# A change to a kernel

A Trainium2 kernel in Tile. Each change is traced through the code before it is run; then its result is given, and at the end why.

## The inputs

From the reference program:

~~~python
D_MODEL = 1024
BATCH = 1
SEQ = 1024
DEPTH = 1
DEC_BATCH = 1
DEC_SEQ = 64
PAST_LEN = 256
CHUNK = 64
N_SB_HEADS = 8
SB_HEAD_DIM = D_MODEL // N_SB_HEADS
D_SB = N_SB_HEADS * SB_HEAD_DIM
SB_BLOCK = 128
N_SG_GROUPS = 4
D_SG = D_MODEL
SG_GROUP_DIM = D_SG // N_SG_GROUPS
SG_CHUNK = 128
N_MEM = 256
N_MEM_HEADS = 4
MEM_HEAD_DIM = D_MODEL // N_MEM_HEADS
D_MEMQ = N_MEM_HEADS * MEM_HEAD_DIM
N_BRANCH = 3
D_FF = -(-8 * D_MODEL // (3 * 256)) * 256
IN_SIZES = (D_SB, D_SB, D_SB, D_SG, D_SG, D_MEMQ)
D_IN = sum(IN_SIZES) + N_BRANCH * D_MODEL
EPS = 1e-6
kernel_name = "stickbreak_gmlp_memory_stream_encoder"
_first_inputs = setup_inputs
_narrow_inputs = setup_inputs
~~~

The reference program's inputs, by name, type and shape:

~~~text
x_prompt: float32 [1, 1024, 1024]
x_sample: float32 [1, 64, 1024]
cache_sb_k: float32 [1, 1, 256, 8, 128]
cache_sb_v: float32 [1, 1, 256, 8, 128]
cache_mem_k: float32 [1, 1, 256, 4, 256]
cache_mem_v: float32 [1, 1, 256, 4, 256]
mem_prompt: float32 [1, 256, 1024]
g_pre_mix: float32 [1, 1024]
w_in: float32 [1, 1024, 9216]
b_gate: float32 [1, 3072]
ln_sg_g: float32 [1, 1024]
ln_sg_b: float32 [1, 1024]
w_spatial: float32 [1, 4, 128, 128]
b_spatial: float32 [1, 4, 128]
g_mem: float32 [1, 1024]
w_mem_kv: float32 [1, 1024, 2048]
w_branch: float32 [1, 3, 1024, 1024]
w_out: float32 [1, 1024, 1024]
g_post_mix: float32 [1, 1024]
g_pre_ffn: float32 [1, 1024]
w_ffn_in: float32 [1, 1024, 5632]
w_ffn_out: float32 [1, 2816, 1024]
g_post_ffn: float32 [1, 1024]
~~~

## The kernel

This version passes the check below. Parts that the changes do not touch are left out, as marked.

~~~python
import math
from contextlib import ExitStack
import concourse.bass as bass
import concourse.tile as tile
from concourse import mybir
from concourse.masks import make_identity
from concourse._compat import with_exitstack
F32 = mybir.dt.float32
F32R = mybir.dt.float32r
AF = mybir.ActivationFunctionType
ALU = mybir.AluOpType
AX = mybir.AxisListType
P = 128
T = 1088
HT = 544
D = 1024
D_FF = 2816
EPS = 1e-6
PAST = 256
# ... lines 20 to 33 left out
OT = 24
SB_GAP = 3
CR_EARLY = 1
# ... lines 37 to 57 left out
class Engine:
    def __init__(self, clocks, name, engine):
        self.clocks, self.name, self.engine = clocks, name, engine
    def __getattr__(self, op):
        fn = getattr(self.engine, op)
        def call(*a, **k):
# ... lines 64 to 66 left out
            if "out" not in k:
                outs.append(rest.pop(0))
# ... lines 69 to 111 left out
    def at(self, *tiles):
        return max([self.wrote.get(x.tensor.name, (0,))[0] for x in tiles], default=0) + self.LATENCY
# ... lines 114 to 124 left out
def encoder_layer(
    ctx: ExitStack,
    tc: tile.TileContext,
    x_prompt, x_sample, cache_sb_k, cache_sb_v, cache_mem_k, cache_mem_v, mem_prompt,
# ... lines 129 to 132 left out
):
    clocks = Clocks()
    clock, at = clocks.t, clocks.at
# ... lines 136 to 139 left out
    arena = ctx.enter_context(tc.tile_pool(name="arena", bufs=1))
# ... lines 141 to 143 left out
    def nm(s):
        cnt[0] += 1
        return f"{s}_{cnt[0]}"
    def A(shape, dt=F32, s="a"):
        return arena.tile(shape, dt, tag="s", name=nm(s), bufs=NSLOT)
    def U(shape, dt=F32, s="u"):
        return arena.tile(shape, dt, tag="u", name=nm(s), bufs=NSMALL)
# ... lines 151 to 162 left out
    def dtile(shape, s):
        return dram.tile(shape, F32, tag=s, name=s)
    def f32(ap):
        return ap.bitcast(F32)
    def f32r(ap):
        return ap.bitcast(F32R)
    def load(dst, src):
        nc.sync.dma_start(dst, src)
    def store(dst, src):
        nc.sync.dma_start(dst, src)
    def act(out, in_, f=AF.Copy, **kw):
        nc.scalar.activation(out, in_, f, **kw)
    def sub(out, a, b):
        nc.vector.tensor_tensor(out, a, b, op=ALU.subtract)
# ... lines 177 to 183 left out
    def split(src, hi, lo):
        n = math.prod(list(src.shape)[1:])
        if src.space == bass.MemoryType.SB and lighter(src, n, DVE_BIAS + 0.07 + 0.00057 * n):
            nc.vector.tensor_copy(hi, src)
        else:
            act(hi, src)
        sub(lo, src, f32(hi))
# ... lines 191 to 200 left out
    nc.vector.memset(mhalf, -0.5)
    cols = keep.tile([P, 80], F32, tag="cols", name="cols")
    c_gmem, c_gpre, c_gffn, c_lng, c_lnb = [cols[:, 8 * i:8 * i + 8] for i in range(5)]
    c_gate = cols[:, 40:64]
    c_gpm, c_gpf = cols[:, 64:72], cols[:, 72:80]
    vlast = keep.tile([P, 8, 9], F32, tag="vlast", name="vlast")
    ones1 = keep.tile([P, 1], F32, tag="ones1", name="ones1")
    nc.vector.memset(ones1, 1.0)
    memk = [dtile([P, 1024], f"memk{h}") for h in range(4)]
    memv = [dtile([P, 1024], f"memv{h}") for h in range(4)]
    mqT = [[dtile([P, T], f"mqT{r}{p}") for p in "hl"] for r in range(8)]
# ... lines 212 to 218 stand in the diff
    gsc = [dtile([P, T], f"gsc{r}") for r in range(24)]
    osc = [dtile([8, P, T], f"osc{i}") for i in range(3)]
    x2sc = dtile([T, D], "x2sc")
    fS = {n: [dtile([P, 512], f"f{n}_{k}") for k in range(11)] for n in ("A11", "A12", "A22", "S1", "S2", "S3", "S4")}
    sS = [dtile([P, 11, 64], f"sS{h}") for h in range(2)]
    due = []
    streams = []
    BACK = [BACKLOG_MEM]
    def later(n, fn, src=()):
        due.append((max([clock[e] for e in ("pe", "act", "dve")]) + 2.5 * n if n else at(*src), fn))
    def tick(all_=False):
        t = max(clock[e] for e in ("pe", "act", "dve"))
        i = 0
        while i < len(due):
            if all_ or due[i][0] <= t:
                due.pop(i)[1]()
            else:
                i += 1
    def stream(*stages):
        st = list(stages)
        streams.append(st)
        return st
    def background(gen, gap, gate=lambda: True):
        last = [clock["pe"]]
        def do():
            last[0] = clock["pe"]
            try:
                next(gen)
                return True
            except StopIteration:
                return False
        stream(("pe", lambda: last[0] + gap if gate() else None, do))
    def go(st):
        again = st[0][2]()
        if again is not True:
            st.pop(0)
# ... lines 255 to 257 left out
    def ready(t):
        best, now = None, None
        for st in streams:
            eng, need, _, *rank = st[0]
# ... lines 262 to 287 left out
    def until(cond):
        while not cond():
            st = ready(float("inf"))
            if st is None:
                assert due
                tick(True)
            else:
                go(st)
    def drain():
        until(lambda: not streams)
# ... lines 298 to 316 left out
    def get_wop0():
        for _ in range(2):
# ... lines 319 to 321 left out
    def wop(fn, *rs):
        wops.append(fn)
# ... lines 324 to 328 left out
    def run(n):
        for _ in range(n):
            ws, fn = steps[pos[0]]
            pos[0] += 1
            tiles = [get_wop(w) for w in ws]
            fn(tiles)
            for w in ws:
                wop_t.pop(w, None)
    def raw_load(srcs, nk):
        def f():
            r = A([P, nk, 256], F32, "raw")
            w = 256 // len(srcs)
            for i, s in enumerate(srcs):
                load(r[:, :, i * w:(i + 1) * w], s.rearrange("(k p) m -> p k m", p=P))
            return r
        raws.append(f)
# ... lines 345 to 349 left out
    X = {}
    def x_alloc(name, s):
        n = SUBS[s][1]
        X[name, s] = (A([P, 4, n], F32R, f"Xh{name}{s}"), A([P, 4, n], F32R, f"Xl{name}{s}"))
    PCOL = {"a": (224, 512), "b": (512, 768), "ab": (224, 768)}
    TCOL = {"a": (0, 288), "b": (288, 544), "ab": (0, 544)}
    def strassen_unit(halves, consume, phases=("ab",)):
# ... lines 357 to 362 left out
        def mk(name):
            def f():
# ... lines 365 to 367 left out
                if name == "S2":
                    s["S1"], s["S2"] = U([P, 4, P]), U([P, 4, P])
                    add(s["S1"], blk("21"), blk("22"))
                    sub(s["S2"], s["S1"], blk("11"))
                elif name == "S3":
                    s["S3"] = U([P, 4, P])
                    sub(s["S3"], blk("11"), blk("21"))
                elif name == "S4":
                    s["S4"] = U([P, 4, P])
                    sub(s["S4"], blk("12"), s["S2"])
# ... lines 378 to 380 left out
        def products(subs):
# ... lines 382 to 384 left out
            def product(w, xname, post):
                def f(tiles):
                    wt = tiles[0] if tiles else st.pop("w" + w)
# ... lines 388 to 391 left out
                    for s in subs:
                        c0, c1 = PCOL[s]
                        until(lambda: READY.get((xname, s), 0) >= SUBS[s][1])
                        xh, xl = X[xname, s]
                        fill(at(wt, xh, xl))
                        for k in range(4):
                            mm3(pt[:, c0:c1], wt[:, 0, k, :], wt[:, 1, k, :], xh[:, k, :], xl[:, k, :], k == 0, k == 3)
# ... lines 399 to 402 left out
                steps.append(([mk(w)] if subs == phases[0] else [], f))
            def C(m, t):
                return st["c"][m][:, t * HT + lo_:t * HT + hi_]
            def u():
                return U([P, HT])[:, lo_:hi_]
# ... lines 408 to 410 left out
            def p2(pt):
                if "c" not in st:
                    st["c"] = [A([P, T], F32, "c") for _ in range(2)]
# ... lines 414 to 426 left out
            def p4(pt):
                add(C(1, 0), pt, v["U3"])
                v.clear()
                if subs == phases[-1]:
                    consume(st.pop("c"))
# ... lines 432 to 441 left out
    def xchunk(k, t, s):
        xh, xl = X[f"B{k // 4 + 1}{t + 1}", s]
        return xh[:, k % 4, :], xl[:, k % 4, :]
    def conv_pair(parts, xf, halves, evac, post=None, pre=None):
# ... lines 446 to 451 left out
        for m in range(2):
            ws = [mk(i, m) for i in range(len(parts))]
            K = sum(nk for _, nk in parts)
            def f(tiles, m=m, K=K):
                if pre:
                    pre(m)
                for hi, chunks in enumerate(halves):
# ... lines 459 to 474 left out
                    if post:
                        post(m, hi)
            steps.append((ws, f))
# ... lines 478 to 484 left out
    def segs(i, prompt, sample):
        r = 0
        for t0, n in tile_rows(i):
            a = t0
            while a < t0 + n:
                e = min(t0 + n, 1024) if a < 1024 else t0 + n
                src = prompt[a:e, :] if a < 1024 else sample[a - 1024:e - 1024, :]
                yield src, r, e - a
# ... lines 493 to 496 left out
    def load_tile(i, prompt, sample, s="xt"):
        t = A([P, D], F32, s)[:nrows(i)]
        for src, r, n in segs(i, prompt, sample):
            load(t[r:r + n, :], src)
# ... lines 501 to 527 left out
    def tr4(d):
        src = d["x"]
        n = src.shape[0]
        for h in range(2):
# ... lines 532 to 534 left out
            yield slice(4 * h, 4 * h + 4), pt[:, :, :n]
# ... lines 536 to 548 left out
    READY = {}
    def form_stages(j, get, gcol):
# ... lines 551 to 554 left out
        def put(name, src):
            if (name, s) not in READY:
                x_alloc(name, s)
            hi, lo = X[name, s]
            split(src, hi[:, :, c:c + n], lo[:, :, c:c + n])
            READY[name, s] = READY.get((name, s), 0) + n
# ... lines 561 to 565 left out
        def f0():
            b0 = d["b0"] = (A if n == P else U)([P, 8, n], F32, "bt0")
# ... lines 568 to 570 left out
            else:
                b1 = d["b1"] = U([P, 8, n], F32, "bt1")
# ... lines 573 to 575 left out
        def f1():
            put("B11", d["b0"][:, :4])
            put("B21", d["b0"][:, 4:])
# ... lines 579 to 585 left out
        def f3():
            b11, b21, b12, b22 = v()
            sub(b11, b12, b11)
            t2 = d["t2"] = U([P, 4, n], F32, "t2")
            sub(t2, b22, b11)
            put("T2", t2)
        def f4():
            b11, b21, b12, b22 = v()
            psub(b12, b22, b12)
            sub(b21, b21, d.pop("t2"))
            put("T1", b11)
        def f5():
            b11, b21, b12, b22 = v()
            put("T3", b12)
        def f6():
            b11, b21, b12, b22 = v()
            put("B22", b22)
        def f7():
            put("T4", v()[1])
# ... lines 605 to 607 left out
        return [scale_stage(lambda: get(i0)), ("pe", tile_ready(i0), f0), ("dve", lambda: at(d["b0"]), f1)] + \
            ([scale_stage(lambda: get(2 * j + 1)), ("pe", tile_ready(2 * j + 1), f2)] if j < 4 else []) + \
            [from_b(k + 1, fn) for k, fn in enumerate((f3, f4, f5, f6, f7))]
    MH = {}
    def memkv_pair(h, kv):
        col = kv * D + h * 256
        parts = [([w_mem_kv[0, kh * 512:(kh + 1) * 512, col:col + 256]], 4) for kh in range(2)]
        st = {}
        def evac(m, hi, pt):
            if m == 0:
                st["t"] = U([P, 2, 256], F32, "mkT")
            act(st["t"][:, m, :], pt[:, :256])
            if m == 1:
                stream(("pe", lambda: max(at(st["t"]), psum_free("t")), fin))
        def fin():
# ... lines 623 to 627 left out
            o = U([P, 2, 256], F32, "mko")
            nc.vector.tensor_copy(o, pt)
            dst = mem_v_prompt if kv else mem_k_prompt
            hl = A([P, 2, 2, 256], F32R, "mhl")
            split(o if kv else t, hl[:, 0], hl[:, 1])
            def put():
                store(dst[0, 0, :, h, :].rearrange("(m p) d -> p m d", p=P), o)
                store((memv if kv else memk)[h], f32(hl).rearrange("p s m d -> p (s m d)"))
            later(0, put, (o, hl))
# ... lines 637 to 642 left out
    def win_halves(col):
        return [[w_in[0, kh * 512:(kh + 1) * 512, col:col + 256]] for kh in range(2)]
    def rows_out(dst, f=None):
        def g(p):
            def consume(c):
# ... lines 648 to 650 left out
                for m in range(2):
                    later(0, lambda m=m: store(dst[2 * p + m], c[m]), [c[m]])
            return consume
        return g
    def split_out(dst, c):
        hi = A([P, T], F32R, "rowh")
        act(hi, c)
        sub(c, c, f32(hi))
        later(0, lambda: store(dst[0], f32(hi)), [hi])
        later(0, lambda: store(dst[1], c), [c])
    def q_out(dst):
        def g(p):
            def consume(c):
                for m in range(2):
                    stream(("act", lambda m=m: at(c[m]), lambda m=m: split_out(dst[2 * p + m], c[m])))
            return consume
        return g
    def gates_out(p):
        def consume(c):
# ... lines 670 to 672 left out
            for m in range(2):
                later(0, lambda m=m: store(gsc[2 * p + m], c[m]), [c[m]])
        return consume
    def transposed(c, fin):
        o = A([P, 9, P], F32, "tm")
        def grp(q):
            def g():
                pt = PT()
                blocks = [0, 1, 2, 3] if q == 0 else [4, 5, 6, 7] if q == 1 else [8]
                for i, b in enumerate(blocks):
                    a = b * P if b < 8 else T - P
# ... lines 684 to 689 left out
        stream(*[("pe", lambda: max(at(c), psum_free("t")), grp(q)) for q in range(3)],
               ("sync", lambda: at(o), lambda: fin(o)))
    def tm_store(dst_p, dst_s, h, o):
        store(dst_p[0, 0, :, h, :].rearrange("(j p) d -> p j d", p=P), o[:, :8, :])
        store(dst_s[0, 0, :, h, :], o[64:, 8, :])
# ... lines 695 to 697 left out
                h = 2 * p + m
                def fin(o, h=h, m=m):
                    tm_store(sb_k_prompt, sb_k_sample, h, o)
                    split_out(kT[h], c[m])
                transposed(c[m], fin)
        return consume
    def v_out(p):
        def consume(c):
            for m in range(2):
                h = 2 * p + m
                act(vlast[:, h, :8], c[m][:, :1024].rearrange("p (j q) -> p j q", j=8)[:, :, P - 1])
# ... lines 709 to 718 stand in the diff
        def ld():
# ... lines 720 to 733 stand in the diff
            sub(b[64:, 8, :], b[64:, 8, :], a[64:, 8, :])
        def sp():
            a, b = d["a"], d["b"]
            hi = A([P, 8, P], F32R, "vrh")
            act(hi, b[:, :8, :])
            sub(a[:, :8, :], b[:, :8, :], f32(hi))
            later(0, lambda: store(vS[h][0], f32(hi).rearrange("p j d -> p (j d)")), [hi])
            def put():
                store(v8S[h], b[64:, 8, :])
                store(vS[h][1], a[:, :8, :].rearrange("p j d -> p (j d)"))
                VD["stored"] += 1
            later(0, put, [a, b])
            d.clear()
        stream(("sync", lambda: 0 if VD["n"] == h and 1 in O_READY and pos[0] >= VD["at"] + VD_GAP else None, ld),
               ("dve", lambda: 0 if pos[0] >= d["p"] + VD_LAG else None, df), ("act", lambda: at(d["b"]), sp))
    def vg_out(p):
        def consume(c):
            for m in range(2):
                ct = 2 * p + m
                act(c[m], c[m], AF.Gelu_apprx_tanh)
                def fin(o, ct=ct):
                    store(vgS[:8, :, ct * P:(ct + 1) * P].rearrange("t p d -> p t d"), o[:, :8, :])
                    store(vgS[8, :64, ct * P:(ct + 1) * P], o[64:, 8, :])
                transposed(c[m], fin)
        return consume
    COL = {n: i * D for i, n in enumerate(["q", "k", "v", "u", "sv", "mq", "g"])}
# ... lines 760 to 764 left out
    BR = [2, 1, 0]
    M = {}
    def load_o(b, t, s, gate=lambda: True):
        o0, n = SUBS[s]
        a = t * HT + o0
        for kh in range(2):
            d = {}
            def ld(kh=kh, d=d):
                r = d["r"] = A([P, 4, n], F32, "oraw")
                load(r, osc[b][kh * 4:kh * 4 + 4, :, a:a + n].rearrange("k p n -> p k n"))
            def sp(kh=kh, d=d):
                name = f"B{kh + 1}{t + 1}"
# ... lines 777 to 783 stand in the diff
        a = t * HT
        for s in "ab":
            o0, n = SUBS[s]
            for k2 in range(4):
                if t == 0:
                    XR[s, k2] = (A([P, 2, 2, n], F32R, "Xrh"), A([P, 2, 2, n], F32R, "Xrl"))
                hi, lo = XR[s, k2]
                for k in range(2):
                    split(M["acc"][2 * k2 + k][:, a + o0:a + o0 + n], hi[:, k, t, :], lo[:, k, t, :])
    def branch_pair(bi, b, p):
        parts = [([w_branch[0, b, kh * 512:(kh + 1) * 512, p * 256:p * 256 + 256]], 4) for kh in range(2)]
        def pre(m):
            g = M["g"] = A([P, T], F32, "grow")
            load(g, gsc[b * 8 + 2 * p + m])
        def evac(m, t, pt):
            c = 2 * p + m
            src = pt[:, 224:768]
            if t == 0 and bi == 0:
                M["acc"][c] = A([P, T], F32, "acc")
# ... lines 803 to 809 left out
        def post(m, t):
            if p == 3 and m == 1:
                if bi < 2:
                    for s in "ab":
                        for st in load_o(BR[bi + 1], t, s):
                            stream(*st)
                else:
                    merged_to_x(t)
        def xf(k, t, s):
            until(lambda: READY.get(("o", b, t, s, k // 4)))
# ... lines 820 to 822 left out
    for bi, b in enumerate(BR):
# ... lines 824 to 826 left out
    def post_stages(i, cols_y, rst, res_load, d, gate):
        n = nrows(i)
        def ld():
            d["x"] = res_load()
            d["y"] = cols_y()
        def tr():
            get_y, _ = d.pop("y")
# ... lines 834 to 840 left out
        return [("sync", lambda: 0 if gate() else None, ld),
# ... lines 842 to 844 left out
    def tile_cols(Y, i, c, pad_n=2):
# ... lines 846 to 849 left out
        pad = U([P, 8, 64], F32, "ypad")
        for q, y in enumerate(Y):
            act(pad[:, q * w:(q + 1) * w, :].rearrange("p m (t n) -> p m t n", t=2), y[:, :, :, a:a + 32])
        return lambda m: pad[:, m, :], [pad]
    def row_stats(tiles, sq, c, R):
        v = {}
        def cols_():
            for i in tiles:
# ... lines 858 to 860 left out
                else:
                    p = U([P, 2, 32], F32, "sqpad")
                    act(p, sq[:, :, a:a + 32])
                    v[i] = p.rearrange("p t n -> p (t n)")
        stream(("act", lambda: at(sq), cols_),
               ("pe", lambda: max(at(*v.values()), psum_free("t")), lambda: R.update(row_rms(tiles, v))))
    def row_rms(tiles, v):
        r = sm.tile([P, 5], F32, tag="rst5", name=nm("rst5"))
        t = PT()
        for n, i in enumerate(tiles):
# ... lines 871 to 877 left out
        return {i: r[:nrows(i), n:n + 1] for n, i in enumerate(tiles)}
    def mix_tail(js, Y, sq, c):
        H, R = {}, {}
        tiles = tiles_of(js)
        row_stats(tiles, sq, c, R)
        done = [0]
        for n, i in enumerate(tiles):
# ... lines 885 to 888 left out
            def keep_x2(i=i, d=d):
                def put(o=d["o"]):
                    r = 0
                    for t0, n in tile_rows(i):
                        store(x2sc[t0:t0 + n], o[r:r + n])
                        r += n
                later(0, put, [d["o"]])
# ... lines 896 to 903 left out
            stream(*st, (e1, n1, sq_))
        for j in js:
            stream(*form_stages(j, lambda i, pop=False: H.pop(i) if pop else H.get(i), c_gffn))
    def out_pair(s, c, n, js, p):
        parts = [([w_out[0, kh * 512:(kh + 1) * 512, p * 256:p * 256 + 256]], 4) for kh in range(2)]
        def evac(m_, hi, pt):
# ... lines 910 to 913 left out
            if m % 2 == 0:
                M["Y"].append(A([P, 2, 2, n], F32, "yT"))
# ... lines 916 to 926 left out
        if n > 128:
            def xf(k, t, s_):
                hi, lo = XR[s, k // 2]
                return hi[:, k % 2, t, c:c + n], lo[:, k % 2, t, c:c + n]
            conv_pair(parts, xf, [[(t, s, cols_of(512 * t, 512 * t + n)) for t in range(2)]], evac)
        else:
            def xf(k, t, s_):
                hi, lo = XR[s, k // 2]
                return hi[:, k % 2, :, c:c + n], lo[:, k % 2, :, c:c + n]
# ... lines 936 to 941 left out
    def forms(f, x):
        k = f % 11
        def put(names):
            for n, src in names:
                store(fS[n][k], src)
                STORED.add((n, k))
        def rows():
            put([("A12", x[:, :512]), ("A22", x[:, 512:1024])] if f >= 11 else [("A11", x[:, :512])])
            store(sS[f // 11][:, k], x[:, 1024:])
            STORED.add(f)
        later(0, rows, [x])
# ... lines 953 to 955 left out
        w, d = ROW.pop("x"), {}
        def s12():
            s = d["s"] = A([P, 2, 512], F32, "fsum")
            add(s[:, 0], w[:, 512:1024], x[:, 512:1024])
            sub(s[:, 1], s[:, 0], w[:, :512])
        def s34():
            s = d["t"] = A([P, 2, 512], F32, "fsum")
            sub(s[:, 0], w[:, :512], w[:, 512:1024])
            sub(s[:, 1], x[:, :512], d["s"][:, 1])
        stream(("dve", lambda: at(x), s12), ("sync", lambda: at(d["s"]), lambda: put([("S1", d["s"][:, 0]), ("S2", d["s"][:, 1])])),
               ("dve", lambda: at(d["s"]), s34),
               ("sync", lambda: at(d["t"]), lambda: put([("S3", d["t"][:, 0]), ("S4", d["t"][:, 1])])))
    def ffn_in_unit(f, phases):
        ca, cb = f * P, D_FF + f * P
        halves = [[w_ffn_in[0, kh * 512:(kh + 1) * 512, ca:ca + P], w_ffn_in[0, kh * 512:(kh + 1) * 512, cb:cb + P]]
                  for kh in range(2)]
# ... lines 972 to 982 left out
    def fout_sample_load(p1):
        small = A([P, 2, 3, 2, 64], F32R, "fs")
        for h in range(2):
            d = {}
            def lds(h=h, d=d):
                d["r"] = A([P, NK, 64], F32, "fsr")
                load(d["r"], sS[h])
            def sps(h=h, d=d):
                q = FO["s", h] = (A([P, 8, 2, 64], F32R, "fs"), small[:, h])
                for i, (a, n) in enumerate(((0, 8), (8, 3))):
                    split(d["r"][:, a:a + n], q[i][:, :n, 0], q[i][:, :n, 1])
                d.clear()
            stream(("sync", lambda h=h: 0 if pos[0] >= p1 + FS_GATE[h] and
                    all(f in STORED for f in range(h * NK, h * NK + NK)) else None, lds),
                   ("act", lambda d=d: at(d["r"]), sps))
    def fout_begin():
        sel = FO["sel"] = U([P, 2, 64], F32, "sel")
        for i in range(2):
            add(sel[:, i], ident[:, :64], ident[:, 64:])
    def w_raw(h, m, k):
        def f():
            if (h, k) not in FO:
                FO[h, k] = A([P, 2, 512], F32, "fw")
            load(FO[h, k][:, m], w_ffn_out[0, (h * NK + k) * P:(h * NK + k + 1) * P, m * 512:(m + 1) * 512])
            return FO[h, k][:, m]
        raws.append(f)
        return len(raws) - 1
    def a_raw(name, k):
        def f():
            until(lambda: (name, k) in STORED)
            x = U([P, 512], F32, "fa")
            load(x, fS[name][k])
            return x
        raws.append(f)
        return len(raws) - 1
    def fsplit(src, between=lambda: None):
# ... lines 1019 to 1021 left out
        sub(t[:, 1], src, f32(t[:, 0]))
# ... lines 1023 to 1027 left out
    def w_sum(name, k):
        t, b = FO[0, k], FO[1, k]
        if name == "p5":
            sub(t[:, 1], t[:, 1], t[:, 0])
        elif name == "p6":
            sub(b[:, 1], b[:, 1], t[:, 1])
        elif name == "p7":
            sub(t[:, 0], b[:, 1], t[:, 0])
        else:
            sub(b[:, 0], b[:, 0], b[:, 1])
    SUMS = {}
    for k in range(NK):
        for n, name in ((NK + 2 * k + 1, "p5"), (3 * NK + k, "p6"), (3 * NK + 6 + k, "p7"), (4 * NK + 6 + k, "p4")):
            SUMS.setdefault(n, []).append((name, k))
# ... lines 1042 to 1054 left out
    SAMPLE = {"p1": (0, True, True), "p2": (1, True, True), "p3": (1, True, False), "p5": (0, False, True)}
# ... lines 1056 to 1059 left out
    def fout_sample(name, w, k):
        h, first, last = SAMPLE[name]
# ... lines 1062 to 1064 left out
        for i in range(2):
            nc.tensor.matmul(FO["e"], lhsT=s, rhs=w[:, i], start=first and k == 0 and i == 0,
                             stop=last and k == NK - 1 and i == 1)
        if k == NK - 1 and last:
            e = FO.pop("e")
            if name == "p1":
                FO["y2"] = U([P, 512], F32, "ys")
                act(FO["y2"], e)
            elif name == "p2":
                FO["y1"] = U([P, 512], F32, "ys")
# ... lines 1075 to 1078 left out
    def sample_out():
        def do():
            y = [FO.pop("y1"), FO.pop("y2")]
# ... lines 1082 to 1090 left out
        stream(("pe", lambda: max(at(FO["y1"], FO["y2"]), psum_free("b")), do))
    SQ, RES = {}, {}
    def square(j, m, src):
        n = src.shape[0]
        ss = sm.tile([P, 1], F32, tag="ssf", name=nm("ssf"), bufs=18)[:n]
        act(U([P, 512], F32, "junk")[:n], src, AF.Square, accum_out=ss)
        SQ.setdefault(j, {})[m] = (ss, src)
        if len(SQ[j]) == 2:
# ... lines 1099 to 1102 left out
            def ld():
                x = RES[j] = A([P, D], F32, "x2r")[:n_]
                load(x, x2sc[j * P:j * P + n_])
            def put(m):
                src = SQ[j][m][1]
                x = RES[j][:, m * 512:(m + 1) * 512]
                nc.vector.scalar_tensor_tensor(x, src, SQ[j]["r"], x, op0=ALU.mult, op1=ALU.add)
            def out(m):
                x = RES[j][:, m * 512:(m + 1) * 512]
                store(y_prompt[0][j * P:(j + 1) * P, m * 512:(m + 1) * 512] if j < 8 else
                      y_sample[0][:, m * 512:(m + 1) * 512], x)
            need = ("dve", lambda: max(at(RES[j], SQ[j]["r"]), at(SQ[j][0][1], SQ[j][1][1])))
            st = [x for m in range(2) for x in ((*need, lambda m=m: put(m)),
                                                ("sync", lambda: at(RES[j]), lambda m=m: out(m)))]
            if j in RES:
                stream(*st)
            else:
                stream(("sync", lambda: 0, ld), *st)
    def res_early(j):
        x = RES[j] = A([P, D], F32, "x2r")
        load(x, x2sc[j * P:j * P + P])
    def pair(pt):
        return pt.rearrange("p (i n) -> p i n", i=2)
    def scaled(j0, m, c, make=None):
        g = FO["g"][:, m * 512:(m + 1) * 512]
        for i in range(2):
# ... lines 1129 to 1132 left out
            stream(*st)
    def fout_post(name, jp, pt):
# ... lines 1135 to 1137 left out
        src = pair(pt)
# ... lines 1139 to 1146 left out
        elif name == "p6":
            t, c = FO["p1", jp], FO.pop(("p3", jp))
            add(t, src, t)
            scaled(2 * jp, 0, FO.pop(("C11", jp)))
            scaled(2 * jp, 1, c, lambda i: add(c[:, i], c[:, i], t[:, i]))
        elif name == "p7":
            t, c = FO["p1", jp], FO.pop(("p5", jp))
# ... lines 1154 to 1160 left out
    def fout_step(name, k):
        ws = fout_ops(name, k)
        def f(tiles):
            w, a = tiles
            if name == "p6" and k == 0:
                FO["g"] = A([P, D], F32, "gpf")
                load(FO["g"], g_post_ffn.to_broadcast([P, D]))
# ... lines 1168 to 1177 left out
            if name in SAMPLE:
                until(lambda: ("s", SAMPLE[name][0]) in FO)
                fout_sample(name, w, k)
        steps.append((ws, f))
    def fout_last():
        kept = []
        def first(k, ws):
            def f(tiles):
# ... lines 1186 to 1188 left out
                if k >= LAST_K:
                    kept.append((w, a))
# ... lines 1191 to 1198 left out
            steps.append((ws, f))
        def rest(j):
            def f(tiles):
                pt = FO["pt", j // 2]
                for k, (w, a) in enumerate(kept):
# ... lines 1204 to 1206 left out
            steps.append(([], f))
        for k in range(NK):
            first(k, fout_ops("p4", k))
        for j in range(4):
            steps.append(([], lambda tiles, j=j: res_early(4 + j)))
# ... lines 1212 to 1218 left out
    CR = {}
    def cross_load(h):
        s = CR[h] = {}
        s["k"], s["v"] = A([P, 2, 2, 256], F32, "kv"), A([P, 2, 2, 256], F32, "kv")
        cc = s["cc"] = A([P, 2, 2, 256], F32, "cc")
        s["q"] = [(A([P, T], F32, "mqh"), A([P, T], F32, "mql")) for _ in range(2)]
        load(cc[:, 0], cache_mem_k[0, 0, :, h, :].rearrange("(m p) d -> p m d", p=P))
        load(s["k"].rearrange("p s m d -> p (s m d)"), memk[h])
        for dt in range(2):
            for i in range(2):
                load(s["q"][dt][i], mqT[2 * h + dt][i])
        load(s["v"].rearrange("p s m d -> p (s m d)"), memv[h])
        load(cc[:, 1], cache_mem_v[0, 0, :, h, :].rearrange("(m p) d -> p m d", p=P))
        s["q"] = [(f32r(a), f32r(b)) for a, b in s["q"]]
        s["k"], s["v"] = f32r(s["k"]), f32r(s["v"])
    def cross_prep(h):
        s = CR[h]
        t = PT().rearrange("p (d m) -> p d m", d=2)
        for dt in range(2):
            for m in range(2):
# ... lines 1239 to 1245 stand in the diff
        es, pts, sums = {}, {}, {}
        def sc(h, g):
            s = CR[h]
            nt = 4 if g < 2 else 1
            kk = s["k"] if g < 2 else s["c"]
            z = (PB() if g < 2 else PT())[:, :nt * 256].rearrange("p (t m) -> p t m", t=nt)
            for ti in range(nt):
                a = (g * 4 + ti) * P if g < 2 else T - P
                for dt in range(2):
                    qh, ql = s["q"][dt]
                    mm3(z[:, ti, :], qh[:, a:a + P], ql[:, a:a + P], kk[:, 0, dt, :], kk[:, 1, dt, :], dt == 0, dt == 1)
# ... lines 1257 to 1259 left out
            nc.vector.tensor_reduce(mx[:, :nt], z, axis=AX.X, op=ALU.max)
# ... lines 1261 to 1265 left out
        def nrm(h, g):
            nt = 4 if g < 2 else 1
            e, sume = es[h, g], sums.pop((h, g))
# ... lines 1269 to 1271 left out
        def trp(h, g):
            e = es.pop((h, g))
            if g < 2:
# ... lines 1275 to 1278 left out
                hi, lo = A([P, 2, 512], F32R, "pth"), A([P, 2, 512], F32R, "ptl")
                split(t, hi, lo)
                pts[h, g] = (hi, lo)
            else:
                t = PT()[:, :256].rearrange("p (m q) -> p m q", m=2)
                for m in range(2):
                    tp(t[:, m, :], e[:, 0, m * P:(m + 1) * P])
                f = A([P, 2, P], F32, "ptf")
                act(f, t)
                pts[h, g] = f
        def pv(h, g):
            s = CR[h]
            v, cc = s["v"], s["cc"]
            if g < 2:
                hi, lo = pts.pop((h, g))
                av = PB().rearrange("p (d q) -> p d q", d=2)
                for dt in range(2):
# ... lines 1296 to 1303 stand in the diff
                for dt in range(2):
# ... lines 1305 to 1321 stand in the diff
        for n in range(len(items) + 3):
            if n < len(items):
                h, g = items[n]
                sc(h, g)
                if g == 0 and 0 < h < 3:
                    cross_load(h + 1)
                if g == 1 and h + 1 < 4:
                    prep = (cross_prep(i) for i in [h + 1])
                yield
            if 0 <= n - 1 < len(items):
                nrm(*items[n - 1])
            if 0 <= n - 2 < len(items):
                trp(*items[n - 2])
                yield
            next(prep, None)
            if 0 <= n - 3 < len(items):
                pv(*items[n - 3])
                yield
            next(prep, None)
    SG = {}
    def sg_setup():
        wsr = U([P, 4, P], F32, "wsr")
        wT = SG["wT"] = U([P, 4, P], F32, "wsT")
        bsp = U([P, 4, P], F32, "bsp")
        load(wsr, w_spatial[0].rearrange("g t s -> t g s"))
        load(bsp.rearrange("p g t -> p (g t)"), b_spatial.rearrange("o g t -> o (g t)").to_broadcast([P, 512]))
# ... lines 1348 to 1352 left out
        for _ in range(3):
            yield
# ... lines 1355 to 1358 left out
        for _ in range(2):
            yield
# ... lines 1361 to 1363 left out
        for ct in range(8):
# ... lines 1365 to 1367 left out
            if ct % 2:
                yield
    def sg_norm():
        done = [0]
        for i in range(9):
            n = P if i < 8 else 64
            d = {}
            def ld(i=i, n=n, d=d):
                v = d["v"] = A([P, D], F32, "vt")[:n]
                load(v, vgS[i][:n])
# ... lines 1378 to 1388 left out
            def put(i=i, n=n, d=d):
                store(vgS[i][:n], d["v"])
                done[0] += 1
                if i < 8:
                    d.clear()
            def ld2(d=d, n=n):
                d["g"], d["b"] = A([P, D], F32, "lng")[:n], A([P, D], F32, "lnb")[:n]
                load(d["g"], ln_sg_g.to_broadcast([n, D]))
                load(d["b"], ln_sg_b.to_broadcast([n, D]))
# ... lines 1398 to 1400 left out
            def put2(d=d):
                store(sg_v_sample[0, 0], d["g"])
                d.clear()
            st = [("sync", lambda i=i: 0 if i < done[0] + 1 else None, ld), ("dve", lambda d=d: at(d["v"]), stats),
                  ("dve", lambda d=d: at(d["r"]), norm), ("sync", lambda d=d: at(d["v"]), put)]
            if i == 8:
                st += [("sync", lambda: 0, ld2), ("dve", lambda d=d: at(d["g"], d["b"]), affine),
                       ("sync", lambda d=d: at(d["g"]), put2)]
            stream(*st)
    def sg_spatial():
        done = [0]
        for ct in range(8):
# ... lines 1413 to 1415 left out
            def ld(ct=ct, sl=sl, d=d):
                v, u = d["v"], d["u"] = A([P, 9, P], F32, "vct"), A([P, T], F32, "urow")
                load(v[:, :8, :], vgS[:8, :, sl].rearrange("t p d -> p t d"))
                load(v[:64, 8, :], vgS[8, :64, sl])
                load(u, uT[ct])
            def mix(ct=ct, g=g, d=d):
# ... lines 1422 to 1427 left out
                o = d["v"] = A([P, T], F32, "sgo")
# ... lines 1429 to 1434 left out
            def gate(d=d):
                mul(d["v"], d["v"], d["u"])
            def put(ct=ct, d=d):
                store(osc[1][ct], d["v"])
                d.clear()
                done[0] += 1
                if ct == 7:
                    SG.clear()
                    O_READY[1] = 0
            stream(("sync", lambda ct=ct: 0 if ct < done[0] + 2 and "bias" in SG else None, ld),
                   ("pe", lambda d=d: max(at(d["v"], SG["bias"]), psum_free("b"), psum_free("t")), mix),
                   ("dve", lambda d=d: at(d["u"], d["v"]), gate), ("sync", lambda d=d: at(d["v"]), put))
    SB = {}
    def sb_load(h):
        assert VD["stored"] > h
        s = SB[h] = {}
        for n, src, w in (("k", kT, T), ("q", qT, T), ("vv", vS, 1024)):
            pair = []
            for i in range(2):
                t = A([P, w], F32, n)
                load(t, src[h][i])
                pair.append(f32r(t))
            s[n] = pair
# ... lines 1458 to 1468 stand in the diff
        s["v8"] = x[:, 640:]
        nc.gpsimd.memset(x[:64, 640:], 0.0)
        load(x[64:, 640:], v8S[h])
    def sb_prep(h):
        s = SB[h]
# ... lines 1474 to 1480 stand in the diff
            nc.gpsimd.tensor_copy(ks[:, i, 256:], f32(s["k"][i][:, 1024:]))
        s["prep"] = True
    BATCH = [[(0, 0), (2, 128), (1, 512)], [(3, 0), (8, 512)], [(4, 0)], [(5, 0)], [(6, 0)], [(7, 0)]]
    def length(i):
        return 320 if i == 8 else (i + 1) * P
    def sb_masks():
        masks = {}
        m = A([P, 1024], F32, "mask")
        nc.gpsimd.memset(m, 1.0)
        nc.gpsimd.affine_select(out=m, in_=m, pattern=[[1, 1024]], base=-895,
                                channel_multiplier=-1, compare_op=ALU.is_gt, fill=0.0)
        for b, batch in enumerate(BATCH):
            if len(batch) == 1:
                masks[b] = m[:, 1024 - length(batch[0][0]):]
            else:
                t = A([P, sum(length(i) for i, _ in batch)], F32, "maskb")
# ... lines 1497 to 1500 left out
    def sb_all():
# ... lines 1502 to 1504 left out
        def z(h, b):
# ... lines 1506 to 1509 left out
            L = sum(length(i) for i, _ in BATCH[b])
            for i, c in BATCH[b]:
                kh, kl = s["k"] if i < 8 else (s["ks"][:, 0, :], s["ks"][:, 1, :])
                Li = length(i)
                qa = i * P if i < 8 else T - P
# ... lines 1515 to 1519 left out
                for q in range(parts):
                    o = base + c + q * w
                    mm3(pt[:, o:o + wm], qh[:, qa:qa + P], ql[:, qa:qa + P], kh[:, q * w:q * w + wm],
# ... lines 1523 to 1525 left out
        def scan(h, b):
            pr = As[h, b]
            L = sum(length(i) for i, _ in BATCH[b])
            nc.vector.tensor_tensor_scan(pr[:, :L][:, ::-1], pr[:, :L][:, ::-1], masks[b][:, ::-1], 1.0,
                                         op0=ALU.mult, op1=ALU.max)
        def trp(h, b):
            a = As.pop((h, b))
# ... lines 1533 to 1535 left out
            for i, c in BATCH[b]:
                offs = [o * P for o in range(i + 1)] if i < 8 else [0, 128, 192]
                for j, o in enumerate(offs):
                    tp(t[:, j0 + j, :], a[:, c + o:c + o + P])
                nb = len(offs)
                segs_.append((i, j0, nb))
                j0 += nb
            parts = []
            for i, j0, nb in segs_:
                if i == 8:
                    f = U([P, 3, P], F32, "ats")
# ... lines 1547 to 1550 left out
                if (h, g) not in ATs:
                    ATs[h, g] = [(A([P, 4, 256], F32R, "ath"), A([P, 4, 256], F32R, "atl"))
                                 for _ in range(1 if g < 2 else 2)]
# ... lines 1554 to 1557 left out
                for q in range((nb + 3) // 4):
                    n = min(4, nb - 4 * q)
                    hi, lo = ATs[h, g][q]
                    parts.append((t[:, j0 + 4 * q:j0 + 4 * q + n, :], hi[:, :n, o:o + P], lo[:, :n, o:o + P]))
            for src, hi, lo in parts:
                act(hi, src)
            for src, hi, lo in parts:
                sub(lo, src, f32(hi))
        def av(h, g):
            s = SB[h]
            pt = PT()
            if h not in osb:
                osb[h] = A([P, T], F32, "osb")
            if g == 8:
                f = ATs.pop((h, 8))
# ... lines 1573 to 1578 left out
            at = ATs.pop((h, g))
            nb = 2 * g + 2
            for j in range(nb):
                hi, lo = at[j // 4]
                mm3(pt[:, :256], vh[:, j, :], vl[:, j, :], hi[:, j % 4, :], lo[:, j % 4, :], j == 0, j == nb - 1)
# ... lines 1584 to 1586 left out
            if g == 3:
                o = osb.pop(h)
                del SB[h]
                def put():
                    store(osc[0][h], o)
                    if h == 7:
                        O_READY[0] = 0
                later(0, put, [o])
# ... lines 1595 to 1599 left out
        for n in range(N + SB_LAG + 1):
            at_item[0] = n
            if n < N:
# ... lines 1603 to 1608 left out
                if b == 1 and h == 7:
                    for i, (t, s) in enumerate(CHUNKS):
                        for st in load_o(BR[0], t, s, lambda i=i: at_item[0] >= O_FIRST + i * O_GAP):
                            stream(*st)
                if n == N - 1:
                    SB["z_done"] = True
                yield
            if 0 <= n - SB_LAG < N:
                trp(*items[n - SB_LAG])
                yield
            if 0 <= n - 1 < N:
                scan(*items[n - 1])
            next(prep, None)
            if 0 <= n - SB_LAG - 1 < N:
                h, b = items[n - SB_LAG - 1]
                for g in AFTER.get(b, []):
                    av(h, g)
                    yield
    mt = []
    for j in range(2):
        xt = A([P, D], F32, "mt")
        load(xt, mem_prompt[0, j * P:(j + 1) * P, :])
        mt.append(xt)
    vecs = U([80, P], F32, "vecs")
    r = 0
    for v, n in ((g_mem, 8), (g_pre_mix, 8), (g_pre_ffn, 8), (ln_sg_g, 8), (ln_sg_b, 8), (b_gate, 24),
                 (g_post_mix, 8), (g_post_ffn, 8)):
        load(vecs[r:r + n, :], v.rearrange("o (r p) -> (o r) p", p=P))
        r += n
    get_wop0()
    MH["h"] = [A([P, 4, 256], F32R, "memh") for _ in range(2)]
    MH["l"] = [A([P, 4, 256], F32R, "meml") for _ in range(2)]
    for j in range(2):
        d = {}
        def fm(j=j, d=d):
# ... lines 1644 to 1649 left out
            READY["mem"] = READY.get("mem", 0) + 1
        stream(rms_stage(lambda j=j: mt[j], d), scale_stage(lambda d=d: d if "r" in d else None),
               ("pe", lambda d=d: max(at(d["x"]), psum_free("t")) if "cols" in READY else None, fm))
    until(lambda: not any(st[0][0] == "act" for st in streams))
# ... lines 1654 to 1656 left out
    READY["cols"] = True
    until(lambda: READY.get("mem") == 2)
    mt.clear()
    H, N = {}, {}
    for n, i in enumerate([0, 1, 2, 3, 8, 4, 5, 6, 7]):
        def ld(i=i):
            H[i] = load_tile(i, x_prompt[0], x_sample[0])
# ... lines 1664 to 1667 left out
            del H[i]
            N[i] = d
        stream(("sync", lambda n=n: 0 if len(H) + len(N) < X_AHEAD else None, ld), (e1, n1, sq_))
    for j in (0, 1, 4, 2, 3):
        stream(*form_stages(j, lambda i, pop=False: N.pop(i) if pop else N.get(i), c_gpre))
    RA[0] = 2
    LA[0] = LA_MEM
    run(n_mem)
    LA[0] = LA_FIRST
    run(7)
    LA[0] = LA_WIN
# ... lines 1679 to 1686 stand in the diff
    for h in range(8):
        v_diff(h)
    run(n_win - 7 * 25 - CR_EARLY)
    p0 = pos[0]
# ... lines 1691 to 1697 stand in the diff
        for _ in range(4):
            yield
        sb_prep(0)
        yield
# ... lines 1702 to 1710 stand in the diff
        breathe()
    background(ot, SB_GAP)
    BACK[0] = BACKLOG
    LA[0] = LA_BR
    run(n_branch)
    M["acc"].clear()
    READY.clear()
    LA[0] = LA_OUT
    BACK[0] = BACKLOG_OUT
    run(n_out)
    XR.clear()
    LA[0] = LA_F1
    run(7 * len(FIRST))
    LA[0] = LA_FIN
    run(n_fin - 7 * len(FIRST) - 7)
# ... lines 1726 to 1728 left out
    run(7)
# ... lines 1730 to 1732 left out
    run(n_fout)
    drain()
_INS = ['x_prompt', 'x_sample', 'cache_sb_k', 'cache_sb_v', 'cache_mem_k', 'cache_mem_v', 'mem_prompt',
# ... lines 1736 to 1742 left out
def kernel(**inputs):
# ... lines 1744 to 1750 left out
    for name in _INS:
        a = _np.ascontiguousarray(inputs[name])
        arrays[f"in_{name}_dram"] = a
        args.append(nc.dram_tensor(f"in_{name}_dram", a.shape, _mybir.dt.from_np(a.dtype), kind="ExternalInput").ap())
    for i, (shape, dtype) in enumerate(_OUTS):
        dt = _mybir.dt.from_np(_np.dtype(dtype))
        args.append(nc.dram_tensor(f"out_{i}_dram", shape, dt, kind="ExternalOutput").ap())
# ... lines 1758 to 1761 left out
~~~

## The check

Each version is built for the chip and then run in the instruction-level simulator with its race detector on. The run must end, and the outputs must be finite and agree with the reference within bounds. A version can fail by a data race, a semaphore race, a deadlock, NaN or inf, wrong values, a read of memory that it has not written, or a refusal by the build. The simulator fills memory that was never written with NaN and refuses most reads of bytes that still belong to an earlier tile. Tile gives a tile its slot at its first write; tiles of one tag take their slots in the order in which the code first writes them, while other ready work may be reordered; a deadlock over slots is found when the kernel is built.

## Change 1, to the kernel above

~~~diff
--- before.py
+++ after.py
@@ -212,7 +212,10 @@
     qT = [[dtile([P, T], f"qT{r}{p}") for p in "hl"] for r in range(8)]
     kT = [[dtile([P, T], f"kT{r}{p}") for p in "hl"] for r in range(8)]
     vS = [[dtile([P, 1024], f"vS{r}{p}") for p in "hl"] for r in range(8)]
-    vtS = [dtile([T, P], f"vtS{r}") for r in range(8)]
+    vtS = [dtile([1025, P], f"vtS{r}") for r in range(8)]
+    vsS = dtile([8, 321, P], "vsS")
+    vcS = [dtile([P, 256], f"vcS{r}") for r in range(8)]
+    osm = [dtile([8, P, T], f"osm{p}") for p in "hl"]
     v8S = [dtile([64, P], f"v8S{r}") for r in range(8)]
     uT = [dtile([P, T], f"uT{r}") for r in range(8)]
     vgS = dtile([9, P, D], "vgS")
@@ -709,10 +712,21 @@
                 act(vlast[:, h, 8:], c[m][:, T - 1:])
                 def fin(o, h=h):
                     tm_store(sb_v_prompt, sb_v_sample, h, o)
-                    store(vtS[h][:1024].rearrange("(j p) d -> p j d", p=P), o[:, :8, :])
-                    store(vtS[h][1024:], o[64:, 8, :])
+                    store(vtS[h][1:].rearrange("(j p) d -> p j d", p=P), o[:, :8, :])
+                    store(vsS[h, 257:], o[64:, 8, :])
                 transposed(c[m], fin)
         return consume
+    def cache_diffs():
+        for h in range(8):
+            x = U([P, 2, 2, P], F32, "vc")
+            for r in range(2):
+                load(x[:, r], vsS[h, r:r + 256].rearrange("(m p) d -> p m d", p=P))
+            for _ in range(2):
+                yield
+            sub(x[:, 0], x[:, 0], x[:, 1])
+            yield
+            store(vcS[h], x[:, 0].rearrange("p m d -> p (m d)"))
+            yield
     VD = {"at": 0, "n": 0, "stored": 0}
     def v_diff(h):
         d = {}
@@ -720,14 +734,9 @@
             VD["at"] = d["p"] = pos[0]
             VD["n"] += 1
             a, b = d["a"], d["b"] = A([P, 9, P], F32, "vta"), A([P, 9, P], F32, "vtb")
-            t = vtS[h]
-            load(a[:, :8, :], t[:1024].rearrange("(j p) d -> p j d", p=P))
-            load(a[64:, 8, :], t[1024:])
-            nc.gpsimd.memset(b[:1, 0, :], 0.0)
-            load(b[1:, 0, :], t[:P - 1])
-            load(b[:, 1:8, :], t[P - 1:8 * P - 1].rearrange("(j p) d -> p j d", p=P))
-            load(b[64:65, 8, :], cache_sb_v[0, 0, PAST - 1:, h, :])
-            load(b[65:, 8, :], t[1024:T - 1])
+            for x, r in ((a, 1), (b, 0)):
+                load(x[:, :8, :], vtS[h][r:r + 1024].rearrange("(j p) d -> p j d", p=P))
+                load(x[64:, 8, :], vsS[h, 256 + r:320 + r])
         def df():
             a, b = d["a"], d["b"]
             sub(b[:, :8, :], b[:, :8, :], a[:, :8, :])
@@ -777,7 +786,18 @@
                 x_alloc(name, s)
                 split(d.pop("r"), *X[name, s])
                 READY["o", b, t, s, kh] = True
-            yield [("sync", lambda: 0 if b in O_READY and gate() else None, ld), ("act", lambda d=d: at(d["r"]), sp)]
+            def ld2(kh=kh):
+                pair = []
+                for i in range(2):
+                    x = A([P, 4, n], F32, "Xo")
+                    load(x, osm[i][kh * 4:kh * 4 + 4, :, a:a + n].rearrange("k p n -> p k n"))
+                    pair.append(f32r(x))
+                X[f"B{kh + 1}{t + 1}", s] = pair
+                READY["o", b, t, s, kh] = True
+            if b == 2:
+                yield [("sync", lambda: 0 if b in O_READY and gate() else None, ld2)]
+            else:
+                yield [("sync", lambda: 0 if b in O_READY and gate() else None, ld), ("act", lambda d=d: at(d["r"]), sp)]
     O_READY = {}
     XR = {}
     def merged_to_x(t):
@@ -1239,7 +1259,6 @@
                 tp(t[:, dt, m * P:(m + 1) * P], s["cc"][:, 0, m, dt * P:(dt + 1) * P])
         s["c"] = A([P, 2, 2, 256], F32R, "chl")
         split(t, s["c"][:, 0], s["c"][:, 1])
-        s["o"] = [A([P, T], F32, "mosb") for _ in range(2)]
         s["left"] = 3
     def cross_all():
         scale = 256 ** -0.5
@@ -1296,8 +1315,8 @@
                     sl = slice(dt * P, (dt + 1) * P)
                     for m in range(2):
                         mm3(av[:, dt, :], v[:, 0, m, sl], v[:, 1, m, sl], hi[:, m, :], lo[:, m, :], m == 0, m == 1)
-                for dt in range(2):
-                    act(s["o"][dt][:, g * 512:(g + 1) * 512], av[:, dt, :])
+                hi, lo = A([P, 2, 512], F32R, "mosh"), A([P, 2, 512], F32, "mosl")
+                c0, n = g * 512, 512
             else:
                 f = pts.pop((h, g))
                 av = PT()[:, :256].rearrange("p (d q) -> p d q", d=2)
@@ -1305,17 +1324,19 @@
                     for m in range(2):
                         nc.tensor.matmul(av[:, dt, :], lhsT=cc[:, 1, m, dt * P:(dt + 1) * P], rhs=f[:, m, :],
                                          start=m == 0, stop=m == 1)
-                for dt in range(2):
-                    act(s["o"][dt][:, 1024:], av[:, dt, 64:])
+                hi, lo = U([P, 2, 64], F32R, "mosh"), U([P, 2, 64], F32, "mosl")
+                av, c0, n = av[:, :, 64:], 1024, 64
+            act(hi, av)
+            sub(lo, av, f32(hi))
             s["left"] -= 1
-            if s["left"] == 0:
-                o = s["o"]
-                def put():
-                    for dt in range(2):
-                        store(osc[2][2 * h + dt], o[dt])
-                    if h == 3:
-                        O_READY[2] = 0
-                later(0, put, o)
+            last = s["left"] == 0
+            def put():
+                for i, x in enumerate((f32(hi), lo)):
+                    store(osm[i][2 * h:2 * h + 2, :, c0:c0 + n].rearrange("r p n -> p r n"), x)
+                if last and h == 3:
+                    O_READY[2] = 0
+            later(0, put, [hi, lo])
+            if last:
                 del CR[h]
         items = [(h, g) for h in range(4) for g in range(3)]
         prep = iter(())
@@ -1458,11 +1479,7 @@
             if n == "k":
                 c = s["c"] = U([P, 4, P], F32, "sbc")
                 load(c[:, :2], cache_sb_k[0, 0, :, h, :].rearrange("(m p) d -> p m d", p=P))
-        load(c[:, 2:], cache_sb_v[0, 0, :, h, :].rearrange("(m p) d -> p m d", p=P))
-        b = s["cb"] = U([P, 2, P], F32, "sbb")
-        nc.gpsimd.memset(b[:1, 0, :], 0.0)
-        load(b[1:, 0, :], cache_sb_v[0, 0, :P - 1, h, :])
-        load(b[:, 1, :], cache_sb_v[0, 0, P - 1:2 * P - 1, h, :])
+        load(c[:, 2:].rearrange("p m d -> p (m d)"), vcS[h])
         s["vv"] = [t.rearrange("p (j d) -> p j d", j=8) for t in s["vv"]]
         x = A([P, 768], F32, "ksv")
         s["ks"] = f32r(x[:, :640]).rearrange("p (s m) -> p s m", s=2)
@@ -1474,7 +1491,6 @@
         t = PT()
         for m in range(2):
             tp(t[:, m * P:(m + 1) * P], s["c"][:, m, :])
-        sub(s["c"][:, 2:], s.pop("cb"), s["c"][:, 2:])
         ks = s["ks"]
         split(t[:, :256], ks[:, 0, :256], ks[:, 1, :256])
         for i in range(2):
@@ -1679,8 +1695,16 @@
     RA[0] = 3
     BACK[0] = BACKLOG
     run(7 * 7)
+    zero = U([8, P], F32, "zero")
+    nc.gpsimd.memset(zero, 0.0)
+    store(vsS[:, 0], zero)
+    store(vsS[:, 1:257].rearrange("h s d -> s h d"), cache_sb_v[0, 0])
+    for h in range(8):
+        store(vtS[h][:1], zero[h:h + 1])
     sg_norm()
-    run(7 * 12)
+    run(7 * 8)
+    background(cache_diffs(), 2)
+    run(7 * 4)
     background(sg_setup(), 2)
     run(7 * 4)
     sg_spatial()
@@ -1691,7 +1715,12 @@
     stream(("sync", lambda: 0 if pos[0] > p0 else None, lambda: cross_load(0)),
            ("sync", lambda: 0 if pos[0] > p0 + CR_NEXT else None, lambda: cross_load(1)),
            ("pe", lambda: max(at(CR[0]["cc"]), psum_free("t")), lambda: cross_prep(0)))
-    run(7 + CR_EARLY)
+    run(7 + CR_EARLY - 2)
+    until(lambda: 0 in CR)
+    cross = cross_all()
+    for _ in range(2):
+        next(cross)
+        run(1)
     BACK[0] = BACKLOG_ATT
     def other():
         sb_load(0)
@@ -1702,9 +1731,9 @@
         yield from sb_all()
     ot = other()
     until(lambda: 1 in CR and "c" in CR[0])
-    for n, _ in enumerate(cross_all()):
+    for n, _ in enumerate(cross):
         tick()
-        if n >= OT:
+        if n >= OT - 2:
             next(ot)
     while "z_done" not in SB:
         next(ot)
~~~

### Trace

1. Hunks in order.
   - DRAM: `vtS` shrinks to 1025 rows; `vsS [8,321,P]`, `vcS` and `osm` are new.
   - `v_out` stores shift one row down `vtS`, and sample rows go to `vsS[h,257:]`. `cache_diffs` is a new generator using one U tile per head.
   - `v_diff` loads `a` and `b` from shifted rows, dropping its memset and the cache load.
   - `load_o` gets `ld2` for `b == 2`, filling `X` straight from `osm`.
   - `cross_prep` loses the `mosb` tiles. `pv` writes `mosh`/`mosl` and stores to `osm` per group.
   - `sb_load` reads `vcS[h]`; `cb` and its subtraction go.
   - The main program fills the zero and cache rows, starts `cache_diffs`, and starts `cross_all` two yields earlier.

2. Row arithmetic of `vtS`. `store(vtS[h][1:]...)` puts v[t] at row t+1, and `store(vtS[h][:1], zero[h:h+1])` puts 0 at row 0. `a` reads rows 1..1024, so block j partition p is v[128j+p]. `b` reads rows 0..1023, so it is v[128j+p-1], with 0 at j=0, p=0. The removed code formed the same thing, middle blocks included (`t[P-1:8*P-1]`).

3. Sample part. `vsS` holds zero at row 0, cache rows 0..255 at 1..256 and sample rows at 257..320, 321 in all. `a[64:,8]` takes 257..320; `b[64:,8]` takes 256..319, so it begins with cache row 255, which was `PAST - 1`. Counts are 64 each. Partitions 0..63 of block 8 stay unwritten, and the printed subtraction there is `b[64:, 8, :]` only.

4. Are those rows written before they are read? The zero and cache stores are emitted after `run(7 * 7)`. `cache_diffs` starts 56 steps later, and `v_diff` later still, gated by `1 in O_READY`. The `fin` stores keep their place in the `transposed` stream. All are accesses to DRAM tiles in one Tile program, so each later read gets a dependency on the writer's completion. The DRAM-to-DRAM copy matches `[256,8,128]` on both sides, and its 512-byte runs give 2048 descriptors, far below the 65,535 per engine the Trainium skill's DMA page states.

5. `zero` is `[8,P]`, fully memset by GpSimd in SBUF, then read by DMAs at single partitions. `store(vsS[:, 0], zero)` is `[8,128]` on both sides. Legal and written first.

6. `cache_diffs` values: r=0 reads rows 0..255 (zero, then cache 0..254) and r=1 reads 1..256 (cache 0..255). `sub(x[:, 0], x[:, 0], x[:, 1])` is previous minus current, the same as the removed `cb - c[:,2:]`. The `(m p)` layout is kept, and `vcS` holds `p (m d)`, reloaded into `c[:, 2:]` in the same order. `x` is 2 KiB per partition, below the existing U tile of 544 floats.

7. Could `sb_load(0)` be emitted before `vcS[0]` is stored? No explicit gate names it. The generator needs four yields per head with a PE gap of 2, about 32 yields in all. From its start to `other()` lie roughly 90 steps, each of twenty-four wide matmuls. Also `assert VD["stored"] > h` requires `v_diff(0)`, which needs the whole of `sg_spatial` finished. Later heads load later still. The scheduling lines of `ready` are left out; on the printed ones the margin is large.

8. `pv`, g<2. `hi, lo` popped from `pts` are rebound only after the matmul loop. `act(hi, av)` reads PSUM into `[P,2,512]`; `sub(lo, av, f32(hi))` has one PSUM input and one SBUF input, legal by the Trainium skill's PSUM page (at most one PSUM tensor input on VectorE). g=2: `av[:, :, 64:]` is `[P,2,64]`, matching the U tiles; column start 1024, n=64. Together 512+512+64 = 1088 = T.

9. `put` closes over locals of one `pv` call, so nothing is shared between groups. Rows `2*h:2*h+2` with r = dt match the former `osc[2][2*h+dt]`. Could `O_READY[2]` be set before group 1 of head 3 is stored? `due` is walked in order, and the due times come from writes on in-order ACT and DVE, so group 1 falls due no later than group 2 and stands earlier in the list. The flag follows all stores.

10. `ld2`. Shapes `[P,4,n]` match `load_o`'s raw tile. `X[...] = pair` holds f32r views as `sb_load` does; unpacking `xh, xl` and `xh[:, k % 4, :]` still work. `mosl` is an F32 tile bitcast after reload, as `split_out` already does for `kT` with `sub(c, c, f32(hi))`. `READY` is set at emission, and the matmul's wait on the DMA comes from the tile dependency. hi+lo restores the value, so numerics match the old split. `osc[2]` is left without reader or writer among the printed lines.

11. Early `cross_all`. Steps: 6+1+1 = 8, formerly 7+1. The first `next` emits `sc(0,0)`, which uses `s["k"]` and `s["q"]`, present once `0 in CR`. The second emits `sc(0,1)` and creates `prep` without advancing it. `s["c"]` and `CR[1]` are first needed later, after `until(lambda: 1 in CR and "c" in CR[0])`. The stream stages are sequential, so `CR[0]["cc"]` is evaluated only after the load. `OT - 2` corrects the restarted enumeration.

12. Slots. The exponent tiles of head 0's first two groups may now be written before `cross_load(1)`. Could this exhaust the arena? Four long-held `mosb` tiles for two heads vanish, and `mosh`/`mosl` are short-lived, with `tick()` after each yield emitting their stores. `ld2` uses two slots per half instead of three. `NSLOT` is not printed, so no total can be formed; the balance falls rather than rises. Between the two `next(cross)` calls and `run(1)`, PSUM tiles rotate in emission order as background streams already do within `run`.

13. Removed waits: the DVE subtraction in `sb_prep` had only `cb` and `c` as operands; its result now arrives by DMA into `c`, whose readers are ordered by tile. Nothing else printed names `cb` or `s["o"]`.

14. Weighing: no fault was found in rows, shapes or ordering. The riskiest new access is the ungated `load(..., vcS[h])`, covered only by the margin of step 7, since the `VD["stored"]` assertion does not name `vcS`; next is slot order in the early cross start, eased by the removed `mosb`. The forecast is a pass.

Verdict before the run: it passes the check (chance of passing: 82 in 100).

### Result

The version passed the check. It also gave the right result on a Trainium2 chip.

## Why change 1 passed

A near version deadlocked:

~~~text
DeadlockException: Deadlock detected!
Tile u_756_5439 (needed by I-5441, InstTensorTensor from kernel.py::64) is waiting for a slot of tag 'u' of pool 'arena' (bufs=11); all of that tag's slots are held by u_755_5438, vc_731_5293, vc_732_5295, vc_737_5317, vc_738_5319, vc_740_5335, vc_741_5337, vc_744_5355, vc_745_5357, vc_749_5390, vc_750_5392.
If the tiles on a line above must be live at the same time, raise bufs= for their tag or give some of them another tag.
  line 1788, in kernel: with _tile.TileContext(nc) as tc:
~~~

From that version to this one:

~~~diff
--- before.py
+++ after.py
@@ -717,14 +717,15 @@
                 transposed(c[m], fin)
         return consume
-    def cache_diff(h):
-        d = {}
-        def ld():
+    def cache_diffs():
+        for h in range(8):
+            x = U([P, 2, 2, P], F32, "vc")
             for r in range(2):
-                x = d[r] = U([P, 2, P], F32, "vc")
-                load(x, vsS[h, r:r + 256].rearrange("(m p) d -> p m d", p=P))
-        def df():
-            sub(d[0], d[0], d[1])
-        stream(("sync", lambda: 0, ld), ("dve", lambda: at(d[0], d[1]) + 2, df),
-               ("sync", lambda: at(d[0]), lambda: store(vcS[h], d[0].rearrange("p m d -> p (m d)"))))
+                load(x[:, r], vsS[h, r:r + 256].rearrange("(m p) d -> p m d", p=P))
+            for _ in range(2):
+                yield
+            sub(x[:, 0], x[:, 0], x[:, 1])
+            yield
+            store(vcS[h], x[:, 0].rearrange("p m d -> p (m d)"))
+            yield
     VD = {"at": 0, "n": 0, "stored": 0}
     def v_diff(h):
@@ -1702,8 +1703,6 @@
         store(vtS[h][:1], zero[h:h + 1])
     sg_norm()
-    run(7 * 7)
-    for h in range(8):
-        run(1 if h < 7 else 0)
-        cache_diff(h)
+    run(7 * 8)
+    background(cache_diffs(), 2)
     run(7 * 4)
     background(sg_setup(), 2)
~~~

The easiest place to break was the `u` tag. The message gives it 11 slots, and `cache_diffs` takes one per head while the Strassen steps take `U` tiles from the same ring.

In the near version each head was its own stream. Its load stage was ready at once (`("sync", lambda: 0, ld)`), took two `vc` tiles, and left the subtraction to a later `dve` stage (`at(d[0], d[1]) + 2`) and the store to a third. New heads were queued with one `run(1)` between them, and none before the last, so loads ran ahead of the code that would release their tiles. The message lists ten `vc` tiles, five heads' worth, plus `u_755_5438`; `u_756_5439`, needed by a TensorTensor, found none. Likely the subtractions and stores that release the `vc` tiles were emitted behind that instruction.

Here one generator serves all heads. It takes a single `x = U([P, 2, 2, P], F32, "vc")` and emits its `sub` and `store(vcS[h], ...)` before the loop reaches the next `U`. At most one `vc` tile ever awaits code not yet emitted, so every older one can drain. The deciding rule: a slot is given at first write, and under the kernel's `tc.manual_schedule()` an instruction that has to wait for one holds up everything written after it on its engine, so a slot that only a later instruction there frees never comes. The count comes from the message.

The trace in hindsight. The forecast was right. The data steps 2, 3, 6, 8 and 10 carried it; none reached the danger the near run exposes. Step 6 measured the size of `x` but never counted how many `vc` tiles can be live, and step 12 weighed slots against `NSLOT` only (the exponent tiles, `mosb`, `mosh`/`mosl` and the tiles of `ld2`), leaving out the `u` tag, which gains `vc`, `zero`, `mosh` and `mosl` and loses `sbb`.

Step 7's "roughly 90 steps" rests on `n_win`, which is not printed: the printed runs give `n_win - 112`. Step 12's placing of the groups before `cross_load(1)` rests on the unprinted `CR_NEXT`. The result settles both doubts for this schedule: `vcS[0]` was ready in time and the slots sufficed.

To carry over. When background work takes tiles from a tag shared with the main steps, count the tiles whose releasing instructions are not yet emitted; streams whose load stage is always ready can pile these up, while one generator that finishes each item first holds one.
